# A change to a kernel

A Trainium2 kernel in Tile for eight cores. Each change is traced through the code before it is run; then its result is given, and at the end why.

## The inputs

From the reference program:

~~~python
D_MODEL = 1024
BATCH = 1
SEQ = 128
DEPTH = 2
DEC_BATCH = 1
DEC_SEQ = 512
PAST_LEN = 128
GRID_W = 64
N_MIXERS = 2
N_ATTN_LAYERS = (DEPTH + 1) // 2
N_POOL_LAYERS = DEPTH // 2
HEAD_DIM = 128
N_HEADS = D_MODEL // HEAD_DIM
N_KV_HEADS = N_HEADS // 4
QKV_DIM = (N_HEADS + 2 * N_KV_HEADS) * HEAD_DIM
ROPE_THETA = 10000.0
Q_BLOCK = 128
POOL_WINDOWS = (2, 4, 8, 16)
N_POOL_GROUPS = len(POOL_WINDOWS)
POOL_GROUP_DIM = D_MODEL // N_POOL_GROUPS
N_EXPERTS = 16
CAPACITY_FACTOR = 2
D_FF_EXPERT = D_MODEL
N_MOD = 6
EPS = 1e-6
kernel_name = "hybrid_dit_attn_pool_ecmoe_step"
_drawn_inputs = setup_float32
def setup_float32(seed: int = 0) -> dict:
    key = jax.random.key(0)
    ks = jax.random.split(key, 20)
    f32 = jnp.float32
    nrm = lambda k, shape, s: jax.random.normal(k, shape, f32) * s
    return {
        "x_prompt": nrm(ks[0], (BATCH, SEQ, D_MODEL), 1.0),
        "x_sample": nrm(ks[1], (DEC_BATCH, DEC_SEQ, D_MODEL), 1.0),
        "cache_k": nrm(ks[2], (DEC_BATCH, N_ATTN_LAYERS, PAST_LEN, N_KV_HEADS, HEAD_DIM), 1.0),
        "cache_v": nrm(ks[3], (DEC_BATCH, N_ATTN_LAYERS, PAST_LEN, N_KV_HEADS, HEAD_DIM), 1.0),
        "c": nrm(ks[4], (DEC_BATCH, D_MODEL), 1.0),
        "c_ctx": nrm(ks[5], (D_MODEL,), 1.0),
        "norm1": 1.0 + nrm(ks[6], (DEPTH, D_MODEL), 0.01),
        "norm2": 1.0 + nrm(ks[7], (DEPTH, D_MODEL), 0.01),
        "w_ada": nrm(ks[8], (DEPTH, D_MODEL, N_MOD * D_MODEL), D_MODEL ** -0.5),
        "b_ada": nrm(ks[9], (DEPTH, N_MOD * D_MODEL), 0.01),
        "w_qkv": nrm(ks[10], (N_ATTN_LAYERS, D_MODEL, QKV_DIM), D_MODEL ** -0.5),
        "q_norm": 1.0 + nrm(ks[11], (N_ATTN_LAYERS, HEAD_DIM), 0.01),
        "k_norm": 1.0 + nrm(ks[12], (N_ATTN_LAYERS, HEAD_DIM), 0.01),
        "w_o": nrm(ks[13], (N_ATTN_LAYERS, N_HEADS * HEAD_DIM, D_MODEL), (N_HEADS * HEAD_DIM) ** -0.5),
        "w_pool": nrm(ks[14], (N_POOL_LAYERS, N_POOL_GROUPS, POOL_GROUP_DIM, POOL_GROUP_DIM), POOL_GROUP_DIM ** -0.5),
        "pool_scale": 1.0 + nrm(ks[15], (N_POOL_LAYERS, D_MODEL), 0.1),
        "w_router": nrm(ks[16], (DEPTH, D_MODEL, N_EXPERTS), D_MODEL ** -0.5),
        "w_e_gate": nrm(ks[17], (DEPTH, N_EXPERTS, D_MODEL, D_FF_EXPERT), D_MODEL ** -0.5),
        "w_e_up": nrm(ks[18], (DEPTH, N_EXPERTS, D_MODEL, D_FF_EXPERT), D_MODEL ** -0.5),
        "w_e_down": nrm(ks[19], (DEPTH, N_EXPERTS, D_FF_EXPERT, D_MODEL), D_FF_EXPERT ** -0.5),
    }
def setup_float32(seed=0):
    import zlib
    import numpy as np
    out = dict(_drawn_inputs(seed))
    spreads = {}
    factors = {'norm1': 4.55, 'q_norm': 6.544, 'k_norm': 6.173, 'norm2': 7.172}
    for name, (base, spread) in spreads.items():
        noise = np.random.default_rng([zlib.crc32(name.encode()), seed]).standard_normal(out[name].shape)
        drawn = base * np.exp(spread * noise) if base else spread * noise
        out[name] = __import__('jax').numpy.asarray(drawn.astype(out[name].dtype))
    for name, factor in factors.items():
        out[name] = (out[name] * factor).astype(out[name].dtype)
    return out
def setup_inputs():
    return {k: jnp.asarray(v).astype(jnp.bfloat16) for k, v in setup_float32(0).items()}
~~~

## The kernel

This version passes the check below. Parts that the changes do not touch are left out, as marked.

~~~python
import numpy as np
import concourse.bass as bass
from concourse import mybir
F32 = mybir.dt.float32
F16 = mybir.dt.float16
BF16 = mybir.dt.bfloat16
ALU = mybir.AluOpType
ACTF = mybir.ActivationFunctionType
AX = mybir.AxisListType
ET = mybir.EngineType
G8 = [list(range(8))]
ALL = ("core_a", "core_b", "hbm")
D = 1024
NR = 112
CX = slice(0, 32)
LT = slice(32, 112)
EPS = 1e-6
NW = 7
FLY = 4
def input_shard_spec():
    return {
        "w_ada": (None, None, ALL),
        "b_ada": (None, ALL),
        "w_e_gate": (None, ALL, None, None),
        "w_e_up": (None, ALL, None, None),
        "w_e_down": (None, ALL, None, None),
    }
def row_tokens(c):
    ctx = [*range(16 * c - 8, 16 * c), *range(16 * c + 16, 16 * c + 24), *range(16 * c, 16 * c + 16)]
    lat = [*(64 * c + 4 * p + q for q in range(4) for p in range(16)), *range(64 * c - 8, 64 * c), *range(64 * c + 64, 64 * c + 72)]
    return [(1, t) for t in ctx] + [(0, t) for t in lat]
def tables():
    rope = np.zeros((8, 128, 2 * NR), np.float32)
    sel = np.zeros((8, 128, 5, NR), np.float32)
    pool = np.zeros((8, 128, 4, NR), np.float32)
    inv = 10000.0 ** (-np.arange(32, dtype=np.float64) / 32)
    for c in range(8):
        toks = row_tokens(c)
        for r, (is_ctx, t) in enumerate(toks):
            n = 128 if is_ctx else 512
            ok = 0 <= t < n
            if is_ctx:
                rope[c, :, r] = 1.0
            else:
                ar, ac = (t // 64) * inv, (t % 64) * inv
                rope[c, :, r] = np.concatenate([np.cos(ar), np.cos(ar), np.cos(ac), np.cos(ac)])
                rope[c, :, NR + r] = np.concatenate([-np.sin(ar), np.sin(ar), -np.sin(ac), np.sin(ac)])
            if ok:
                if is_ctx:
                    sel[c, t, 0, r] = 1.0
                else:
                    sel[c, t // 4, 1 + t % 4, r] = 1.0
                for g, w in enumerate((2, 4, 8, 16)):
                    lo, hi = max(t - w // 2, 0), min(t + w - w // 2, n)
                    for k, (kc, kt) in enumerate(toks):
                        if kc == is_ctx and 0 <= kt < n:
                            if lo <= kt < hi:
                                pool[c, k, g, r] += 1.0 / (hi - lo)
                            if kt == t:
                                pool[c, k, g, r] -= 1.0
    p = np.arange(128)
    iota = np.concatenate([1000 + np.arange(64), np.arange(16)]).astype(np.float32)
    core16 = np.concatenate([sel.reshape(8, 128, 5 * NR), pool.reshape(8, 128, 4 * NR), np.broadcast_to(iota, (8, 128, 80))], 2)
    ids = np.stack([4 * p + q for q in range(4)], 1)
    flat = ids.T.reshape(-1)
    ties = [np.where(flat[None, 128 * q :] < ids[:, q : q + 1], -2e-38, 0.0) for q in range(4)]
    ties.append(2e-38 * np.sign(p[None, :] - p[:, None]))
    pick = np.zeros((128, 2, 128), np.float32)
    for j in range(2):
        pick[2 * (p // 16) + j, j, p] = 1.0
    all16 = np.concatenate([*ties, pick.reshape(128, 256)], 1)
    perm = np.zeros((128, 128), np.float32)
    perm[p ^ 32, p] = 1.0
    slotv = np.stack([p % 16, *(1000 + 16 * q + p % 16 for q in range(4))], 1)
    off = np.zeros((128, 5, 2), np.float32)
    for q in range(4):
        off[:, 1 + q] = 1000 + 128 * q + (63.5 if q == 3 else 0)
    mask = np.zeros((128, 2), np.float32)
    mask[LT, 0] = 1
    mask[CX, 1] = 1
    maskt = np.zeros((128, 128), np.float32)
    maskt[0:2] = mask.T
    all32 = np.concatenate([np.eye(128), perm, slotv, off.reshape(128, 10), mask, maskt], 1)
    return core16, all16, all32, rope
def vcol(v, n, t, w):
    return v[:, 4 * n : 4 * n + 4, t : t + 1].broadcast_to([128, 4, w])
def kernel(tc, ins, outs):
    from contextlib import ExitStack
    import ml_dtypes
    nc = tc.nc
    V, A, P, T, S = nc.vector, nc.scalar, nc.gpsimd, nc.tensor, nc.sync
    core16, all16, all32, rope_np = tables()
    SYNC = mybir.DependencyInfo(mybir.DependencyClass.Sync, mybir.DependencyReason.DATA)
    pid = nc.partition_id()
    with ExitStack() as es:
        const = es.enter_context(tc.tile_pool(name="const", bufs=1))
        wpool = es.enter_context(tc.tile_pool(name="wexp", bufs=1))
        banks = ExitStack()
        psum = [es.enter_context(tc.tile_pool(name="psa", bufs=4, space=bass.MemoryType.PSUM))]
        pss = banks.enter_context(tc.tile_pool(name="pss", bufs=2, space=bass.MemoryType.PSUM))
        turn = [0]
        x = const.tile([128, 8, NR], F32, name="x")
        ea = es.enter_context(ExitStack())
        at = ea.enter_context(tc.tile_pool(name="attn", bufs=1))
        es.enter_context(tc.manual_schedule(engines={ET.PE, ET.DVE, ET.Activation, ET.Pool, ET.SP}))
        def ps(dtype=F32):
            turn[0] += 1
            return psum[turn[0] % len(psum)].tile([128, 512 if dtype == F32 else 1024], dtype, name="ps", tag="ps")
        def ps2():
            return pss.tile([128, 1024], F32, name="ps2", tag="ps2")
        flying = []
        def load(out, in_, after=None):
            i = S.dma_start(out=out, in_=in_)
            if after is not None:
                tc.add_manual_dep(i.ins, after.ins.name, SYNC, reason="exchange first")
            if len(flying) >= FLY:
                tc.add_manual_dep(i.ins, flying[-FLY].ins.name, SYNC, reason="few in flight")
            flying.append(i)
            return i
        def const_tab(name, arr, dt, npdt):
            t = const.tile(list(arr.shape), dt, name=name)
            return t, nc.inline_tensor(np.ascontiguousarray(arr.astype(npdt)), name="tab_" + name)
        craw = const.tile([128, 2, 8], BF16, name="craw")
        S.dma_start(out=craw[:, 0, :], in_=ins["c"][0].rearrange("(p k) -> p k", k=8))
        S.dma_start(out=craw[:, 1, :], in_=ins["c_ctx"][:].rearrange("(p k) -> p k", k=8))
        c32, c32d = const_tab("c32", all32, F32, np.float32)
        xb = at.tile([NR, D], BF16, name="xb")
        xs, xp = ins["x_sample"][0], ins["x_prompt"][0]
        xown = xs[bass.ds(pid * 64, 64), :].rearrange("(p q) f -> q p f", q=4)
        A.dma_start(out=xb[32:64, :], in_=xown[0:2])
        A.dma_start(out=xb[64:96, :], in_=xown[2:4])
        A.dma_start(out=xb[16:32, :], in_=xp[bass.ds(pid * 16, 16), :])
        A.dma_start(out=xb[96:104, :], in_=xs[bass.ds(((pid * 8 + 63) & 63) * 8, 8), :])
        badv = at.tile([28, 128], BF16, name="badv")
        P.dma_start(out=badv[0:12, :], in_=ins["b_ada"].rearrange("l (b p) -> (l b) p", p=128))
        P.dma_start(out=xb[0:8, :], in_=xp[bass.ds(((pid * 2 + 15) & 15) * 8, 8), :])
        P.dma_start(out=xb[8:16, :], in_=xp[bass.ds(((pid * 2 + 2) & 15) * 8, 8), :])
        P.dma_start(out=xb[104:112, :], in_=xs[bass.ds(((pid * 8 + 8) & 63) * 8, 8), :])
        A.preload_act_table_set("silu_and_others")
        wada = at.tile([128, 8, 768], BF16, name="wada", tag="wada")
        w0v = ins["w_ada"][0].rearrange("(p k) n -> p k n", k=8)
        S.dma_start(out=wada[:, 0:2, :], in_=w0v[:, 0:2, :])
        S.dma_start(out=c32[:, 0:128], in_=c32d[:, 0:128])
        for h in range(1, 4):
            S.dma_start(out=wada[:, 2 * h : 2 * h + 2, :], in_=w0v[:, 2 * h : 2 * h + 2, :])
        vecs = at.tile([64, 128], BF16, name="vecs")
        P.dma_start(out=badv[12:28, :], in_=ins["norm1"].rearrange("l (b p) -> (l b) p", p=128))
        for a, b, src in ((0, 1, ins["q_norm"]), (1, 2, ins["k_norm"]), (2, 18, ins["norm2"]), (18, 26, ins["pool_scale"])):
            P.dma_start(out=vecs[a:b, :], in_=src.rearrange("l (b p) -> (l b) p", p=128))
            if a == 1:
                P.dma_start(out=c32[:, 128:401], in_=c32d[:, 128:401])
        idf, pmat, slotv, off, mask2, maskt = (c32[:, a:b] for a, b in ((0, 128), (128, 256), (256, 261), (261, 271), (271, 273), (273, 401)))
        rope = at.tile([128, 2, NR], F32, name="rope")
        roped = nc.inline_tensor(np.ascontiguousarray(rope_np.astype(np.float32)), name="ropetab")
        P.dma_start(out=rope[:], in_=roped[bass.ds(pid, 1), :, :].squeeze(0).rearrange("p (a b) -> p a b", a=2))
        wqv = ins["w_qkv"][0].rearrange("(k p) n -> p k n", p=128)
        wkv = wpool.tile([128, 8, D], BF16, name="wkv", tag="we", bufs=NW)
        ckb = at.tile([128, 256], BF16, name="ckb")
        P.dma_start(out=ckb[:], in_=ins["cache_k"][0, 0].rearrange("t h d -> t (h d)"))
        cvb = at.tile([128, 256], BF16, name="cvb")
        P.dma_start(out=cvb[:], in_=ins["cache_v"][0, 0].rearrange("t h d -> t (h d)"))
        eps = const.tile([128, 1], F32, name="eps")
        V.memset(eps[:], EPS)
        ones = const.tile([128, 128], BF16, name="ones")
        V.memset(ones[:], 1.0)
        mhalf = const.tile([128, 1], BF16, name="mhalf")
        V.memset(mhalf[:], -0.5)
        onef = const.tile([128, 128], F32, name="onef")
        V.memset(onef[:], 1.0)
        sil = const.tile([128, 2, 8], F32, name="sil")
        A.activation(out=sil[:], in_=craw[:], func=ACTF.Silu)
        A.preload_act_table_set("natural_log_exp_and_others")
        silT = const.tile([128, 8, 4], BF16, name="silT")
        silv = sil[:].rearrange("p a k -> p k a")
        V.tensor_copy(silT[:, :, 0:2], silv)
        V.tensor_tensor(out=silT[:, :, 2:4], in0=silv, in1=silT[:, :, 0:2], op=ALU.subtract)
        idb = const.tile([128, 128], BF16, name="idb")
        V.tensor_copy(idb[:], idf)
        idh = const.tile([128, 128], F16, name="idh")
        P.tensor_copy(idh[:], idf)
        def rsqrt(out, in_, n):
            A.activation(out=out, in_=in_, func=ACTF.Ln, scale=1.0 / n, bias=eps[0 : in_.shape[0], :])
            A.activation(out=out, in_=out, func=ACTF.Exp, scale=-0.5)
# ... lines 184 to 186 left out
        ss0 = at.tile([NR, 1], F32, name="ss0")
        xnr = wpool.tile([NR, D], F32, name="xnr", tag="we", bufs=NW)
        A.activation(out=xnr[:], in_=xb[:], func=ACTF.Square, accum_out=ss0[:])
        rs0 = at.tile([NR, 1], F32, name="rs0")
        rsqrt(rs0[:], ss0[:], D)
        V.tensor_scalar(out=xnr[:], in0=xb[:], scalar1=rs0[:], scalar2=None, op0=ALU.mult)
        V.tensor_copy(x[:].rearrange("p a b -> p (a b)"), px[:, 0 : 8 * NR])
        def ada_mm(pm, ks):
            for k in ks:
                for b in range(6):
                    T.matmul(pm[:, 4 * b : 4 * b + 4], lhsT=wada[:, k, 128 * b : 128 * b + 128], rhs=silT[:, k, :], start=(k == 0 and b == 0), stop=(k == 7 and b == 5))
        def heads_psum(H, n=NR):
            return ps()[:, 0 : n * H].rearrange("p (a b) -> p a b", b=n)
        def normed_transposed(n):
            pxv = heads_psum(4)
            for k in range(4):
                T.transpose(pxv[:, k, :], xnr[:, 512 * n + 128 * k : 512 * n + 128 * k + 128], idf[0:NR, 0:NR])
            return pxv
        vec = const.tile([128, 54], F32, name="vec")
# ... lines 206 to 213 left out
        def late_vectors():
            pv = ps(BF16)
            T.transpose(pv[:, 0:26], vecs[0:26, :], idb[0:26, 0:26])
            V.tensor_copy(vec[:, 28:54], pv[:, 0:26])
            return pv
        def rope_tables():
            pg = ps()
            T.matmul(pg[:, 0:2], lhsT=pmat, rhs=vec[:, 28:30], start=True, stop=True)
            gp = at.tile([128, 2], F32, name="gp")
            V.tensor_copy(gp[:], pg[:, 0:2])
            for i in (1, 0):
                ct = at.tile([128, NR], F32, name=f"ct{i}")
                st = at.tile([128, NR], F32, name=f"st{i}")
                P.tensor_scalar(out=ct[:], in0=rope[:, 0, :], scalar1=vec[:, 28 + i : 29 + i], scalar2=None, op0=ALU.mult)
                P.tensor_scalar(out=st[:], in0=rope[:, 1, :], scalar1=gp[:, i : i + 1], scalar2=None, op0=ALU.mult)
                tabs[i] = (ct, st)
        tabs = {}
        mods, A1, A2 = [], [], []
        ada_mine = [const.tile([128, 12], F32, name=f"mine{l}") for l in range(2)]
        ada_all = [const.tile([128, 8, 12], F32, name=f"mods{l}") for l in range(2)]
        def ada_send(l, pm, cc, sem):
            pmv = pm[:, 0:24].rearrange("p (b t) -> p b t", t=4)
            mine = ada_mine[l]
            mv = mine[:].rearrange("p (b t) -> p b t", t=2)
            V.tensor_tensor(out=mv, in0=pmv[:, :, 0:2], in1=vec[:, 6 * l : 6 * l + 6].unsqueeze(2).broadcast_to([128, 6, 2]), op=ALU.add)
            i = V.tensor_tensor(out=mv, in0=pmv[:, :, 2:4], in1=mv, op=ALU.add)
            n = cc.remote_dma_broadcast_einops(ada_all[l][:], mine[:], remote_sem=sem, repeat="R p f -> S p R f")
            cc.wait_inc(sem, n, acquire=[ada_all[l][:]])
            return i
        def ada_scales(l, which):
            m = ada_all[l][:].rearrange("p r (b t) -> p (r b) t", t=2)
            if not which:
                mods.append(m)
            at_, v0 = ((8, 12), (32, 30))[which]
            a = const.tile([128, 8, 2], F32, name=f"a{at_}{l}")
            nv = vec[:, v0 + 8 * l : v0 + 8 * l + 8].unsqueeze(2).broadcast_to([128, 8, 2])
            V.scalar_tensor_tensor(out=a[:], in0=m[:, at_ : at_ + 8, :], scalar=1.0, in1=nv, op0=ALU.add, op1=ALU.mult)
            (A2 if which else A1).append(a)
        def warm(n):
            pj = ps()
            for _ in range(n):
                T.matmul(pj[:].rearrange("p (a b) -> p a b", a=4), lhsT=ones[:], rhs=ones[:].unsqueeze(1).broadcast_to([128, 4, 128]), start=True, stop=True)
        V_all = at.tile([128, 5, 256], F16, name="V_all")
        kT = at.tile([128, 8, 2, 2, 80], F16, name="kT")
        with tc.collective(replica_groups=G8, sems=4, shared_outs=[ada_all[0][:], V_all[:], kT[:], ada_all[1][:]]) as cc:
# ... lines 259 to 265 left out
            wq = wpool.tile([128, 8, D], BF16, name="wq", tag="we", bufs=NW)
            for h in range(4):
                load(wq[:, :, 256 * h : 256 * h + 256], wqv[:, :, 256 * h : 256 * h + 256])
            h1 = at.tile([128, 8, NR], F32, name="h1")
            h1T = at.tile([128, 2, 8, NR], F16, name="h1T")
# ... lines 271 to 284 left out
            def projT(pv, w, heads, ks, by_head=False):
                loops = [(i, k) for k in ks for i in range(len(heads))] if not by_head else [(i, k) for i in range(len(heads)) for k in ks]
                for i, k in loops:
                    for hl in range(2):
                        c = heads[i]
                        T.matmul(pv[:, i, :], lhsT=w[:, k, c : c + 128], rhs=h1T[:, hl, k, :], start=(k == 0 and hl == 0 and i == 0), stop=(k == 7 and hl == 1 and i == len(heads) - 1))
            def rotate_pe(pv, H, nm):
                qf = at.tile([128, H, NR], F32, name="qf" + nm, bufs=2)
                A.copy(qf[:], pv)
                prv = heads_psum(H)
                T.matmul(prv, lhsT=pmat, rhs=qf[:], start=True, stop=True)
                return qf, prv
            def rotate_mul(qf, prv, which, H, nm):
                ct, st = tabs[which]
                t1 = at.tile([128, H, NR], F32, name="t1" + nm)
                P.tensor_tensor(out=t1[:], in0=qf[:], in1=ct[:].unsqueeze(1).broadcast_to([128, H, NR]), op=ALU.mult)
                V.tensor_tensor(out=qf[:], in0=prv, in1=st[:].unsqueeze(1).broadcast_to([128, H, NR]), op=ALU.mult)
                V.tensor_tensor(out=qf[:], in0=qf[:], in1=t1[:], op=ALU.add)
            pk = heads_psum(2)
            projT(pk, wkv, [0, 128], range(8))
            kf = at.tile([128, 2, NR], F32, name="qfk")
            A.copy(kf[:], pk)
            sqk = at.tile([128, 2, NR], F32, name="sqk")
            A.activation(out=sqk[:], in_=pk, func=ACTF.Square)
            pv_ = ps()
            def vproj(ks):
                for k in ks:
                    for hl in range(2):
                        T.matmul(pv_[0:NR, 0:256], lhsT=h1T[:, hl, k, :], rhs=wkv[:, k, 256:512], start=(k == 0 and hl == 0), stop=(k == 7 and hl == 1))
# ... lines 314 to 317 left out
            rsk = at.tile([128, 2, NR], F32, name="rsk")
# ... lines 319 to 321 left out
            kTm = at.tile([128, 2, 2, 80], F16, name="kTm")
            V.tensor_copy(kTm[:, :, 0, :], kf[:, :, 16:96])
            ksent = V.tensor_tensor(out=kTm[:, :, 1, :], in0=kf[:, :, 16:96], in1=kTm[:, :, 0, :], op=ALU.subtract)
            n = cc.remote_dma_broadcast_einops(kT[:].rearrange("p r a b c -> p r (a b c)"), kTm[:].rearrange("p a b c -> p (a b c)"), remote_sem=cc.sems[2], repeat="R p f -> S p R f")
            cc.wait_inc(cc.sems[2], n, acquire=[kT[:]])
            lsc = const.tile([128, 1], F32, name="lsc")
            V.memset(lsc[:], float(np.log(128.0 ** -0.5)))
            ML = 107
            A0 = (0, 107, 213)
            qlat = at.tile([128, 2, 8, 80], F16, name="qlat")
            qctx = at.tile([128, 2, 8, 32], F16, name="qctx")
            rq = at.tile([128, 2, 4], F32, name="rq")
            qst = {}
            def q_squares(g, pq):
                sl = at.tile([128, 4, 80], F32, name="sql")
                sc = at.tile([128, 4, 32], F32, name="sqc")
                A.activation(out=sl[:], in_=pq[:, :, LT], func=ACTF.Square)
                A.activation(out=sc[:], in_=pq[:, :, CX], func=ACTF.Square)
                return sl, sc
            def q_pe(g, pq):
                qf, prv = rotate_pe(pq, 4, "q")
                sl, sc = q_squares(g, pq)
                prs = ps()
                slf = sl[:].rearrange("p a b -> p (a b)")
                for t, a in enumerate(A0):
                    T.matmul(prs[0:ML, t : t + 1], lhsT=slf[:, a : a + ML], rhs=onef[:, 0:1], start=True, stop=True)
                T.matmul(prs[:, 3:4], lhsT=sc[:].rearrange("p a b -> p (a b)"), rhs=onef[:, 0:1], start=True, stop=True)
                qst[g] = qf, prv, prs
            def q_post(g):
                qf, prv, prs = qst[g]
                rotate_mul(qf, prv, 0, 4, "q")
            def q_norms(g):
                for rows, cols in ((slice(0, ML), slice(0, 3)), (slice(0, 128), slice(3, 4))):
                    o = rq[rows, g, cols]
                    A.activation(out=o, in_=qst[g][2][rows, cols], func=ACTF.Ln, scale=1.0 / 128, bias=eps[rows, :])
                    A.activation(out=o, in_=o, func=ACTF.Exp, scale=-0.5, bias=lsc[rows, :])
            def q_split(g):
                hs = slice(4 * g, 4 * g + 4)
                qf = qst[g][0]
                A.copy(qlat[:, 0, hs, :], qf[:, :, LT])
                A.copy(qctx[:, 0, hs, :], qf[:, :, CX])
                V.tensor_tensor(out=qlat[:, 1, hs, :], in0=qf[:, :, LT], in1=qlat[:, 0, hs, :], op=ALU.subtract)
                V.tensor_tensor(out=qctx[:, 1, hs, :], in0=qf[:, :, CX], in1=qctx[:, 0, hs, :], op=ALU.subtract)
            def q_heads(g):
                return [512 * g + 128 * i for i in range(4)]
            ckT = at.tile([128, 2, 128], BF16, name="ckT")
# ... lines 368 to 380 left out
            vh = at.tile([NR, 256], F16, name="vh")
            A.copy(vh[:], pv_[0:NR, 0:256])
            n = cc.remote_dma_broadcast_einops(V_all[:], vh[16:96, :], remote_sem=cc.sems[1], repeat="R (q p) f -> S (R p) q f", sizes=dict(q=5))
            cc.wait_inc(cc.sems[1], n, acquire=[V_all[:]])
            q_norms(0)
            wrb = const.tile([128, 2, 8, 16], BF16, name="wrb")
            P.dma_start(out=wrb[:], in_=ins["w_router"].rearrange("l (k p) e -> p l k e", p=128))
            cc16 = const.tile([128, 1088], F16, name="cc16")
            c16d = nc.inline_tensor(np.ascontiguousarray(core16.astype(np.float16)), name="core16")
            P.dma_start(out=cc16[:], in_=c16d[bass.ds(pid, 1), :, :].squeeze(0))
            ca16 = const.tile([128, 1664], BF16, name="ca16")
# ... lines 392 to 397 left out
            oT = at.tile([128, 8, NR], F16, name="oT")
            PT = [at.tile([128, 5, 320], F16, name="pT", bufs=2) for _ in range(2)]
            PC = [at.tile([128, 128], F16, name="pcT", bufs=2) for _ in range(2)]
# ... lines 401 to 417 left out
            def soft_max(i):
                g, t = tiles[i]
                s = st8[i]
                M, w = (128, 128) if t == 3 else (ML, 640)
                mx = at.tile([128, 1], F32, name="mx", bufs=3)
                V.reduce_max(out=mx[0:M], in_=s[0:M, 0:w], axis=AX.X)
                nb = at.tile([128, 1], F32, name="nb", bufs=3)
                rr = rq[0:M, g, t : t + 1]
                V.scalar_tensor_tensor(out=nb[0:M], in0=mx[0:M], scalar=-1.0, in1=rr, op0=ALU.mult, op1=ALU.mult)
                st8[i] = s, nb, rr
            def soft_exp(i):
                g, t = tiles[i]
                s, nb, rr = st8[i]
                M, w = (128, 128) if t == 3 else (ML, 640)
                pe = at.tile([128, 640], F16, name="pe", bufs=3)
                sm = at.tile([128, 1], F32, name="sm", bufs=3)
                A.activation(out=pe[0:M, 0:w], in_=s[0:M, 0:w], func=ACTF.Exp, bias=nb[0:M], scale=rr, accum_out=sm[0:M])
                st8[i] = pe, sm
            RI = [at.tile([128, 448], F32, name="ri")] * 2
            pri = {}
            def transp(i):
                g, t = tiles[i]
                pe, sm = st8.pop(i)
                M, w = (128, 128) if t == 3 else (ML, 640)
                pt = ps(F16)
                ptv = pt[:, 0:640].rearrange("p (a b) -> p a b", a=5)
                for q in range(w // 128):
                    T.transpose(ptv[:, q, 0:M], pe[0:M, 128 * q : 128 * q + 128], idh[0:M, 0:M])
                return ptv
            def inverse(i, sm):
                M = 128 if tiles[i][1] == 3 else ML
                V.reciprocal(out=sm[0:M], in_=sm[0:M])
                dg = at.tile([128, 128], F32, name="dg", bufs=2)
                P.tensor_scalar(out=dg[0:M, 0:M], in0=idf[0:M, 0:M], scalar1=sm[0:M], scalar2=None, op0=ALU.mult)
                return dg
            def keep(i, ptv):
                g, t = tiles[i]
                if t == 3:
                    V.tensor_copy(PC[g][:], ptv[:, 0, :])
                else:
                    a0 = A0[t]
                    A.copy(PT[g][:, 0:3, a0 : a0 + ML], ptv[:, 0:3, 0:ML])
                    V.tensor_copy(PT[g][:, 3:5, a0 : a0 + ML], ptv[:, 3:5, 0:ML])
            def spread(i, dg):
                g, t = tiles[i]
                M = 128 if t == 3 else ML
                c0 = 320 if t == 3 else A0[t]
                if t == 0:
                    pri[g] = ps()
                T.matmul(pri[g][:, c0 : c0 + M], lhsT=onef[0:M, :], rhs=dg[0:M, 0:M], start=True, stop=True)
            def flat(g, c=slice(0, 448)):
                A.copy(RI[g][:, c], pri[g][:, c])
            def pv_mul(g):
                dsl = slice(128 * g, 128 * g + 128)
                po = ps()
                for q in range(5):
                    T.matmul(po[:, 0:320], lhsT=V_all[:, 1 + q, dsl] if q < 4 else cvb[:, dsl], rhs=PT[g][:, q, :], start=(q == 0), stop=(q == 4))
                T.matmul(po[:, 320:448], lhsT=V_all[:, 0, dsl], rhs=PC[g][:], start=True, stop=True)
                return po
            def pv_div(g, po):
                hs = slice(4 * g, 4 * g + 4)
                ri = RI[g]
                V.tensor_tensor(out=oT[:, hs, LT], in0=po[:, 0:320].rearrange("p (a b) -> p a b", a=4), in1=ri[:, 0:320].rearrange("p (a b) -> p a b", a=4), op=ALU.mult)
                V.tensor_tensor(out=oT[:, hs, CX], in0=po[:, 320:448].rearrange("p (a b) -> p a b", a=4), in1=ri[:, 320:448].rearrange("p (a b) -> p a b", a=4), op=ALU.mult)
            scores(0)
            wo = wpool.tile([128, 8, D], BF16, name="wo", tag="we", bufs=NW)
            for h in range(4):
                load(wo[:, 2 * h : 2 * h + 2, :], ins["w_o"][0].rearrange("(k p) n -> p k n", p=128)[:, 2 * h : 2 * h + 2, :], ksent if h == 0 else None)
            wada = at.tile([128, 8, 768], BF16, name="wada", tag="wada")
# ... lines 487 to 490 left out
            def load_columns(l, j, which):
                wexp[l, j, which] = wpool.tile([128, 8, D], BF16, name=f"we{l}{j}{which}", tag="we", bufs=NW)
                src = ins["w_e_" + which][l, j].rearrange("(k p) n -> p k n", p=128)
                for m in range(4):
                    cs = slice(256 * m, 256 * m + 256)
                    load(wexp[l, j, which][:, :, cs], src[:, :, cs])
            def load_expert(l, j, which, after=None, ks=range(8)):
                if (l, j, which) not in wexp:
                    wexp[l, j, which] = wpool.tile([128, 8, D], BF16, name=f"we{l}{j}{which}", tag="we", bufs=NW)
                src = ins["w_e_" + which][l, j].rearrange("(k p) n -> p k n", p=128)
                for i, h in enumerate(ks):
                    load(wexp[l, j, which][:, h, :], src[:, h, :], after if i == 0 else None)
            load_expert(0, 0, "gate")
            load_expert(0, 0, "up")
            wpl = const.tile([128, 4, 2, 256], BF16, name="wpl")
# ... lines 506 to 513 left out
            wf = const.tile([128, 8, 32], F32, name="wf")
            wr = const.tile([128, 2, 8, 16], F32, name="wr")
            knb = at.tile([128, 2, 128], BF16, name="knb")
            kvo = const.tile([128, 2, 256], BF16, name="kvo")
            def router_weights(l, step=None):
                if step in (None, 0):
                    for t in range(2):
                        P.tensor_tensor(out=wf[:, :, 16 * t : 16 * t + 16], in0=wr[:, l, :, :], in1=A2[l][:, :, t : t + 1].broadcast_to([128, 8, 16]), op=ALU.mult)
                if step in (None, 1):
                    wra.append(const.tile([128, 8, 2, 32], F16, name=f"wra{l}", tag="wra"))
                    P.tensor_copy(wra[l][:, :, 0, :], wf[:])
                if step in (None, 2):
                    P.tensor_tensor(out=wra[l][:, :, 1, :], in0=wf[:], in1=wra[l][:, :, 0, :], op=ALU.subtract)
            def router_bias(l):
# ... lines 528 to 530 left out
                bs = const.tile([2, 16], F32, name=f"bs{l}")
# ... lines 532 to 535 left out
                rb = const.tile([NR, 16], F32, name=f"rb{l}")
# ... lines 537 to 539 left out
            def residual(views, gv):
                for n in range(2):
                    b4 = slice(4 * n, 4 * n + 4)
                    for eng, r0, r1, t in ((P, 0, 32, 1), (V, 32, NR, 0)):
                        tmp = const.tile([128, 4, 32 if t else 80], F32, name=f"tmpr{t}", bufs=2)
                        V.tensor_tensor(out=tmp[:], in0=views[n][:, :, r0:r1], in1=vcol(gv, n, t, r1 - r0), op=ALU.mult)
                        eng.tensor_tensor(out=x[:, b4, r0:r1], in0=x[:, b4, r0:r1], in1=tmp[:], op=ALU.add)
                    yield n
            pwv = []
            def out_proj(n, heads):
                for h in heads:
                    for i in range(4):
                        b = 4 * n + i
                        T.matmul(pwv[n][:, i, :], lhsT=wo[:, h, 128 * b : 128 * b + 128], rhs=oT[:, h, :], start=(h == 0 and i == 0), stop=(h == 7 and i == 3))
            dgs = {}
            for i in range(8):
# ... lines 556 to 560 left out
                if i == 7:
                    banks.close()
                    psum.append(es.enter_context(tc.tile_pool(name="psb", bufs=4, space=bass.MemoryType.PSUM)))
# ... lines 564 to 612 left out
        sq = const.tile([128, 8, NR], F16, name="sq")
        def row_stats(res, router=None):
            pts = []
            pr = None if router is None else ps()
            pq = ps()
            def logits(a, n):
                for k in range(4 * n, 4 * n + 4):
                    for b in range(2 - a):
                        T.matmul(pr[0:NR, 0:32], lhsT=xsp[:, a, k, :], rhs=wra[router][:, k, b, :], start=(k == 0 and a == 0 and b == 0), stop=(k == 7 and a == 1))
            def rows(n):
                pt = ps()
                for k in range(4):
                    T.transpose(pt[0:NR, 128 * k : 128 * k + 128], x[:, 4 * n + k, :], idf)
                pts.append(pt)
            xsp = None if router is None else const.tile([128, 2, 8, NR], F16, name="xsp", tag="xsp")
            hp = None if router is not None else fp.tile([NR, D], F16, name="hh", bufs=2)
            for n in res:
                b4 = slice(4 * n, 4 * n + 4)
                if router is not None:
                    A.copy(xsp[:, 0, b4, :], x[:, b4, :])
                if n:
                    V.scalar_tensor_tensor(out=sq[:, b4, :], in0=x[:, b4, :], scalar=2.0 ** -12, in1=x[:, b4, :], op0=ALU.mult, op1=ALU.mult)
                else:
                    A.activation(out=sq[:, b4, :], in_=x[:, b4, :], func=ACTF.Square, scale=2.0 ** -6)
                if router is None:
                    warm(1 + n)
                if router is None:
                    rows(n)
                    (V.tensor_copy if n else A.copy)(hp[:, 512 * n : 512 * n + 512], pts[n][0:NR, :])
                for k in range(4 * n, 4 * n + 4):
                    T.matmul(pq[0:NR, 0:1], lhsT=sq[:, k, :], rhs=ones[:, 0:1], start=(k == 0), stop=(k == 7))
                if router is not None:
                    logits(0, n)
            rs = const.tile([NR, 1], F32, name="rs", bufs=2)
            rsqrt(rs[:], pq[0:NR, 0:1], D / 4096)
            if router is None:
                warm(2)
                return hp, rs
            for n in range(2):
                b4 = slice(4 * n, 4 * n + 4)
                (V if n else P).tensor_tensor(out=xsp[:, 1, b4, :], in0=x[:, b4, :], in1=xsp[:, 0, b4, :], op=ALU.subtract)
                logits(1, n)
            for n in range(2):
                rows(n)
            return pts, rs, pr
        def normed_rows(fp, pts, rs, pr):
            hh = fp.tile([NR, D], F16, name="hh", bufs=2)
            A.activation(out=hh[:, 0:512], in_=pts[0][0:NR, :], func=ACTF.Copy, scale=rs[:])
            i = V.tensor_scalar(out=hh[:, 512:1024], in0=pts[1][0:NR, :], scalar1=rs[:], scalar2=None, op0=ALU.mult)
            return hh, i
# ... lines 663 to 667 left out
        P.dma_start(out=outs[2].rearrange("a b t h d -> (a b t) (h d)"), in_=kvo[:, 0, :])
        P.dma_start(out=outs[3].rearrange("a b t h d -> (a b t) (h d)"), in_=kvo[:, 1, :])
        ea.close()
        fp = es.enter_context(tc.tile_pool(name="ffn", bufs=1))
        def ffn(l, pt_rs, extra):
            h_all = fp.tile([128, 5, D], F16, name="h_all")
            ac = fp.tile([128, 5, 2], F32, name="ac")
            rk_all = fp.tile([128, 5, 8, 2], F16, name="rk_all")
            ya = [fp.tile([128, 5, D], F16, name=f"ya{j}") for j in range(2)]
            with tc.collective(replica_groups=G8, sems=8, shared_outs=[h_all[:], ac[:], rk_all[:], ya[0][:], ya[1][:]]) as cc:
                pts, rs, pr = pt_rs
                lg = fp.tile([NR, 16], F32, name="lg")
                for r, c in ((slice(32, 64), 0), (slice(64, 112), 0), (CX, 16)):
                    V.scalar_tensor_tensor(out=lg[r, :], in0=pr[r, c : c + 16], scalar=rs[r, :], in1=rbias[l][r, :], op0=ALU.mult, op1=ALU.add)
                rm = fp.tile([NR, 1], F32, name="rm")
                V.reduce_max(out=rm[:], in_=lg[:], axis=AX.X, negate=True)
                aff = fp.tile([NR, 16], F32, name="aff")
                rsum = fp.tile([NR, 1], F32, name="rsum")
# ... lines 686 to 688 left out
                n = cc.remote_dma_broadcast_einops(ac[:], aff[16:96, :], remote_sem=cc.sems[0], rearrange="R (q p) (S j) -> S (R p) q j", sizes=dict(q=5, j=2))
                cc.wait_inc(cc.sems[0], n, acquire=[ac[:]])
                hh, hsent = normed_rows(fp, *pt_rs)
                A.preload_act_table_set("silu_and_others")
                n = cc.remote_dma_broadcast_einops(h_all[:], hh[16:96, :], remote_sem=cc.sems[1], repeat="R (q p) f -> S (R p) q f", sizes=dict(q=5))
                cc.wait_inc(cc.sems[1], n, acquire=[h_all[:]])
                if l == 1:
                    load_expert(1, 1, "gate", hsent)
# ... lines 697 to 714 left out
                df = fp.tile([128, 4, 128], F32, name="df")
                sg4 = fp.tile([128, 4, 128], BF16, name="sg4")
# ... lines 717 to 722 left out
                r1 = fp.tile([128, 5, 2], F32, name="r1")
                V.memset(r1[:, 4, :], 0.0)
                cmp = [fp.tile([128, 1152], BF16, name="cmp", bufs=2) for _ in range(2)]
# ... lines 726 to 742 left out
                rk = fp.tile([128, 5, 2], F16, name="rk")
# ... lines 744 to 746 left out
                sx = fp.tile([128, 2, 16], F16, name="sctx")
                V.tensor_tensor(out=sx[:], in0=iotac.unsqueeze(1).broadcast_to([128, 2, 16]), in1=rk[:, 0, :].unsqueeze(2).broadcast_to([128, 2, 16]), op=ALU.is_equal)
                s1 = fp.tile([128, 4, 2, 64], F16, name="slat")
                V.tensor_tensor(out=s1[:].rearrange("p a b c -> p (a b) c"), in0=iotal.unsqueeze(1).broadcast_to([128, 8, 64]), in1=rk[:, 1:5, :].rearrange("p a b -> p (a b)").unsqueeze(2).broadcast_to([128, 8, 64]), op=ALU.is_equal)
                n = cc.remote_dma_broadcast_einops(rk_all[:], rk[:], remote_sem=cc.sems[2], repeat="R p q j -> S p q R j")
                cc.wait_inc(cc.sems[2], n, acquire=[rk_all[:]])
                xeT = fp.tile([128, 8, 2, 80], F16, name="xeT")
                sh2 = mods[l][:, 24:32, :]
# ... lines 755 to 759 left out
                for n in range(2):
                    pg = ps()
                    for b in range(4):
                        c0 = 512 * n + 128 * b
                        for q in range(4):
                            T.matmul(pg[:, 128 * b : 128 * b + 128], lhsT=h_all[:, 1 + q, c0 : c0 + 128], rhs=s1[:, q, :, :].rearrange("p a b -> p (a b)"), start=(q == 0), stop=(q == 3))
                    pgl.append(pg)
                tx = fp.tile([128, 8, 2, 16], F32, name="tx")
                tl = [fp.tile([128, 2, 2, 64], F32, name=f"tl{n}") for n in range(2)]
                V.tensor_tensor(out=tx[:].rearrange("p b j s -> p b (j s)"), in0=pgx[:, 0:256].rearrange("p (b c) -> p b c", b=8), in1=A2[l][:, :, 1:2].broadcast_to([128, 8, 32]), op=ALU.mult)
                V.tensor_tensor(out=xeT[:, :, :, 0:16], in0=tx[:], in1=sh2[:, :, 1:2].unsqueeze(3).broadcast_to([128, 8, 2, 16]), op=ALU.add)
                for n in range(2):
                    b0 = 4 * n
                    V.tensor_tensor(out=tl[n][:].rearrange("p b j s -> p b (j s)"), in0=pgl[n][:, 0:256].rearrange("p (b c) -> p b c", b=2), in1=A2[l][:, b0 : b0 + 2, 0:1].broadcast_to([128, 2, 128]), op=ALU.mult)
                    V.tensor_tensor(out=xeT[:, b0 : b0 + 2, :, 16:80], in0=tl[n][:], in1=sh2[:, b0 : b0 + 2, 0:1].unsqueeze(3).broadcast_to([128, 2, 2, 64]), op=ALU.add)
                    for b in range(2, 4):
                        A.activation(out=xeT[:, b0 + b, :, 16:80], in_=pgl[n][:, 128 * b : 128 * b + 128].rearrange("p (j s) -> p j s", j=2), func=ACTF.Identity, scale=A2[l][:, b0 + b, 0:1], bias=sh2[:, b0 + b, 0:1])
                lo, hi = (16, 96) if l else (0, NR)
                nr = hi - lo
                W = [fp.tile([128, 5, nr], F16, name=f"W{j}") for j in range(2)]
                ra = fp.tile([16, 2, nr], F16, name="ra")
                def token_ranks():
                    p = ps()
                    for q in range(5):
                        T.matmul(p[0:16, 0:nr], lhsT=rk_all[:, q, :, :].rearrange("p a b -> p (a b)"), rhs=sel[:, q, lo:hi], start=(q == 0), stop=(q == 4))
                    T.transpose(p[0:16, 128 : 128 + NR], aff[:], idf[0:NR, 0:NR])
                    A.copy(ra[:, 0, :], p[0:16, 0:nr])
                    A.activation(out=ra[:, 1, :], in_=p[0:16, 128 + lo : 128 + hi], func=ACTF.Copy, scale=16.0)
                def combine_weights():
                    pb = ps()
                    for j in range(2):
                        T.matmul(pb[:, 2 * nr * j : 2 * nr * (j + 1)], lhsT=pick[0:16, j, :], rhs=ra[:].rearrange("p a b -> p (a b)"), start=True, stop=True)
                    wb = fp.tile([128, 2, 2, nr], F32, name="wb")
                    A.copy(wb[:].rearrange("p j a b -> p (j a b)"), pb[:, 0 : 4 * nr])
                    yield
                    for j in range(2):
                        for q in range(5):
                            V.scalar_tensor_tensor(out=W[j][:, q, :], in0=wb[:, j, 0, :], scalar=slotv[:, q : q + 1], in1=wb[:, j, 1, :], op0=ALU.is_equal, op1=ALU.mult)
                        yield
                act = [fp.tile([128, 8, 80], F16, name="act", bufs=2) for _ in range(2)]
                def hidden(j, n, kparts, between=None):
                    pa, pu = ps(), ps()
                    for ks in kparts:
                        for p, which in ((pa, "gate"), (pu, "up")):
                            if p is pu and between:
                                between()
                            w = wexp[l, j, which]
                            for i in range(4):
                                f = slice(128 * (4 * n + i), 128 * (4 * n + i) + 128)
                                for k in ks:
                                    one = len(kparts) == 1
                                    T.matmul(p[:, 80 * i : 80 * i + 80], lhsT=w[:, k, f], rhs=xeT[:, k, j, :], start=(k == 0 and (one or i == 0)), stop=(k == 7 and (one or i == 3)))
                    sg = fp.tile([128, 320], F32, name="sg", bufs=2)
                    A.activation(out=sg[:], in_=pa[:, 0:320], func=ACTF.Silu)
                    V.scalar_tensor_tensor(out=act[j][:, 4 * n : 4 * n + 4, :].rearrange("p a b -> p (a b)"), in0=sg[:], scalar=1.0 / 16, in1=pu[:, 0:320], op0=ALU.mult, op1=ALU.mult)
                def down_cols():
                    wd = wexp[l, 0, "down"]
                    yt = fp.tile([128, 8, 80], F16, name="sg", bufs=2)
                    for n in range(2):
                        py = ps()[:, 0:320].rearrange("p (a b) -> p a b", a=4)
                        for k in range(8):
                            for i in range(4):
                                b = 4 * n + i
                                T.matmul(py[:, i, :], lhsT=wd[:, k, 128 * b : 128 * b + 128], rhs=act[0][:, k, :], start=(k == 0 and i == 0), stop=(k == 7 and i == 3))
                        V.tensor_tensor(out=yt[:, 4 * n : 4 * n + 4, :], in0=py, in1=g2c[l][:, 4 * n : 4 * n + 4, :], op=ALU.mult)
                    return yt
                def send_cols(yt):
                    ye = fp.tile([80, D], F16, name="ye", bufs=2)
                    pt = ps(F16)
                    for b in range(8):
                        T.transpose(pt[0:80, 128 * b : 128 * b + 128], yt[:, b, :], idh[:])
                    got = A.copy(ye[:], pt[0:80, :])
                    if l == 0:
                        load_expert(1, 0, "gate", got, range(4, 8))
                    nn = cc.remote_dma_broadcast_einops(ya[0][:], ye[:], remote_sem=cc.sems[3], repeat="R (q p) f -> S (R p) q f", sizes=dict(q=5))
                    cc.wait_inc(cc.sems[3], nn, acquire=[ya[0][:]])
                def down_rows():
                    wd = wexp[l, 1, "down"]
                    ye = fp.tile([80, D], F16, name="ye", bufs=2)
                    for n in range(2):
                        pys = [ps(), ps()]
                        for ks in (range(4), range(4, 8)) if n == 0 and l == 0 else (range(8),):
                            for i in range(2):
                                c0 = 512 * n + 256 * i
                                for k in ks:
                                    T.matmul(pys[i][0:80, 0:256], lhsT=act[1][:, k, :], rhs=wd[:, k, c0 : c0 + 256], start=(k == 0), stop=(k == 7))
                        for i in range(2):
                            m = 2 * n + i
                            cs = slice(256 * m, 256 * m + 256)
                            last = V.tensor_tensor(out=ye[:, cs], in0=pys[i][0:80, 0:256], in1=g2r[l][:, cs], op=ALU.mult)
                            nn = cc.remote_dma_broadcast_einops(ya[1][:, :, cs], ye[:, cs], remote_sem=cc.sems[4 + m], repeat="R (q p) f -> S (R p) q f", sizes=dict(q=5))
                            cc.wait_inc(cc.sems[4 + m], nn, acquire=[ya[1][:, :, cs]])
                    return last
                K8 = [range(8)]
                gate_cols(l)
# ... lines 855 to 869 left out
                down_rows()
                pzv = [heads_psum(4, nr) for n in range(2)]
                for j in range(2):
                    for n in range(2):
                        for i in range(4):
                            b = 4 * n + i
                            for q in range(5):
                                c = T.matmul(pzv[n][:, i, :], lhsT=ya[j][:, q, 128 * b : 128 * b + 128], rhs=W[j][:, q, :], start=(j == 0 and q == 0 and i == 0), stop=(j == 1 and q == 4 and i == 3))
                        if n == 0:
                            last = c
                    if j == 0:
                        continue
                    if l == 0:
                        load_expert(1, 0, "up", last)
                        warm(2)
                return add_halves(pzv, lo, hi)
        def add_halves(views, lo, hi):
            for n in range(2):
                b4 = slice(4 * n, 4 * n + 4)
                V.tensor_tensor(out=x[:, b4, lo:hi], in0=x[:, b4, lo:hi], in1=views[n], op=ALU.add)
                yield n
        g2r, g2c = {}, {}
        def gate_cols(l):
            g2c[l] = fp.tile([128, 8, 80], F16, name="df")
            for c, t, w in ((slice(0, 16), 1, 16), (slice(16, 80), 0, 64)):
                P.tensor_copy(g2c[l][:, :, c], mods[l][:, 40:48, t : t + 1].broadcast_to([128, 8, w]))
        def gate_rows(l):
            g2r[l] = const.tile([80, D], F16, name="g2r", tag="xsp")
            pt = ps(F16)
            for b in range(8):
                T.transpose(pt[0:80, 128 * b : 128 * b + 128], g2c[l][:, b, :], idh[:])
            A.copy(g2r[l][:], pt[0:80, :])
        g1p = const.tile([128, 8, 2], F32, name="g1p")
        def extra0():
            load_expert(1, 0, "gate", None, range(4))
            ada_scales(1, 0)
            ada_scales(1, 1)
            router_weights(1)
            P.tensor_tensor(out=g1p[:], in0=mods[1][:, 16:24, :], in1=vec[:, 46:54].unsqueeze(2).broadcast_to([128, 8, 2]), op=ALU.mult)
            yield
            bias = router_bias(1)
            next(bias)
            yield
            next(bias)
            yield
        def extra1():
            for _ in range(3):
                yield
        res = ffn(0, pt_rs, extra0())
        load_expert(1, 0, "down")
        hp, rs = row_stats(res)
        pms = fp.tile([NR, 4, NR], F16, name="pms")
        V.tensor_scalar(out=pms[:], in0=poolm[0:NR], scalar1=rs[:], scalar2=None, op0=ALU.mult)
        dT = fp.tile([128, 8, NR], F16, name="dT")
# ... lines 924 to 935 left out
                for k in range(2):
                    T.matmul(ppv[n][:, i, :], lhsT=wpl[:, g, k, 128 * m : 128 * m + 128], rhs=dT[:, 2 * g + k, :], start=(k == 0), stop=(k == 1))
        warm(4)
        pt_rs = row_stats(residual(ppv, g1p[:]), 1)
        res = ffn(1, pt_rs, extra1())
        xo = fp.tile([80, D], BF16, name="hh", bufs=2)
        fin = fp.tile([128, 5, D], BF16, name="h_all")
        lat_o = outs[1][0].rearrange("(c q) f -> c q f", q=4)
        with tc.collective(replica_groups=G8, sems=2, shared_outs=[fin[:]]) as cc:
            for n in res:
                cs = slice(512 * n, 512 * n + 512)
                pt = ps()
                for k in range(4):
                    T.transpose(pt[0:80, 128 * k : 128 * k + 128], x[:, 4 * n + k, 16:96], idf)
                A.copy(xo[:, cs], pt[0:80, :])
                nn = cc.remote_dma_broadcast_einops(fin[:, :, cs], xo[:, cs], remote_sem=cc.sems[n], repeat="R (q p) f -> S (R p) q f", sizes=dict(q=5))
                cc.wait_inc(cc.sems[n], nn, acquire=[fin[:, :, cs]])
            for n in range(2):
                cs = slice(512 * n, 512 * n + 512)
                A.dma_start(out=outs[0][0][:, cs], in_=fin[:, 0, cs])
                S.dma_start(out=lat_o[:, :, cs], in_=fin[:, 1:5, cs])
~~~

## The check

Each version is built for the chip and then run in the instruction-level simulator with its race detector on. The run must end, and the outputs must be finite and agree with the reference within bounds. A version can fail by a data race, a semaphore race, a deadlock, NaN or inf, wrong values, a read of memory that it has not written, or a refusal by the build. The simulator fills memory that was never written with NaN and refuses most reads of bytes that still belong to an earlier tile. Tile gives a tile its slot at its first write; tiles of one tag take their slots in the order in which the code first writes them, while other ready work may be reordered; a deadlock over slots is found when the kernel is built. The race detector takes semaphore waits and drains, with what follows from them, as order. Queue order serves between TensorE's matmuls and transposes, except in the row-tile case below; on another engine it does not order a compute instruction's write after an earlier compute instruction's read, whatever the distance. It also counts as data races, when nothing orders them, two engines on one PSUM bank and 32-partition quadrant, reads included; two matmuls from different row tiles of one tiling mode into one bank and quadrant; and two Pool instructions in which different Q7 cores both read or both write the same 16 partitions, the cores being counted from each operand's start partition. A wait on an engine's compute instruction covers its earlier compute instructions. Most reads of SBUF or PSUM bytes last written under another tensor's name are refused, padding included.

## Change 1, to the kernel above

~~~diff
--- before.py
+++ after.py
@@ -87,6 +87,7 @@
 def kernel(tc, ins, outs):
     from contextlib import ExitStack
     import ml_dtypes
+    from concourse.libnrt import CoreAddress, get_dma_mask_from_physical, logical_to_physical_core_id
     nc = tc.nc
     V, A, P, T, S = nc.vector, nc.scalar, nc.gpsimd, nc.tensor, nc.sync
     core16, all16, all32, rope_np = tables()
@@ -830,7 +831,7 @@
                         T.transpose(pt[0:80, 128 * b : 128 * b + 128], yt[:, b, :], idh[:])
                     got = A.copy(ye[:], pt[0:80, :])
                     if l == 0:
-                        load_expert(1, 0, "gate", got, range(4, 8))
+                        load_expert(1, 0, "gate", got, range(4, 7))
                     nn = cc.remote_dma_broadcast_einops(ya[0][:], ye[:], remote_sem=cc.sems[3], repeat="R (q p) f -> S (R p) q f", sizes=dict(q=5))
                     cc.wait_inc(cc.sems[3], nn, acquire=[ya[0][:]])
                 def down_rows():
@@ -880,14 +881,22 @@
                     if j == 0:
                         continue
                     if l == 0:
-                        load_expert(1, 0, "up", last)
+                        load_expert(1, 0, "gate", last, range(7, 8))
+                        load_expert(1, 0, "up")
                         warm(2)
-                return add_halves(pzv, lo, hi)
+                return add_final(pzv) if l else add_halves(pzv, lo, hi)
         def add_halves(views, lo, hi):
             for n in range(2):
                 b4 = slice(4 * n, 4 * n + 4)
                 V.tensor_tensor(out=x[:, b4, lo:hi], in0=x[:, b4, lo:hi], in1=views[n], op=ALU.add)
                 yield n
+        def add_final(views):
+            xf = const.tile([128, 8, 80], F32, name="xf", tag="xsp")
+            for n in range(2):
+                b4 = slice(4 * n, 4 * n + 4)
+                V.tensor_tensor(out=xf[:, b4, 0:64].rearrange("f b (p q) -> f b p q", q=4), in0=x[:, b4, 32:96].rearrange("f b (q p) -> f b p q", q=4), in1=views[n][:, :, 16:80].rearrange("f b (q p) -> f b p q", q=4), op=ALU.add)
+                V.tensor_tensor(out=xf[:, b4, 64:80], in0=x[:, b4, 16:32], in1=views[n][:, :, 0:16], op=ALU.add)
+                yield n, xf
         g2r, g2c = {}, {}
         def gate_cols(l):
             g2c[l] = fp.tile([128, 8, 80], F16, name="df")
@@ -912,7 +921,10 @@
             yield
             next(bias)
             yield
+        fins = []
         def extra1():
+            fins.append(wpool.tile([80, 8, D], BF16, name="fin", tag="we", bufs=NW))
+            P.memset(fins[0][:].bitcast(F32), 0.0)
             for _ in range(3):
                 yield
         res = ffn(0, pt_rs, extra0())
@@ -939,18 +951,26 @@
         pt_rs = row_stats(residual(ppv, g1p[:]), 1)
         res = ffn(1, pt_rs, extra1())
         xo = fp.tile([80, D], BF16, name="hh", bufs=2)
-        fin = fp.tile([128, 5, D], BF16, name="h_all")
-        lat_o = outs[1][0].rearrange("(c q) f -> c q f", q=4)
+        fin = fins[0]
         with tc.collective(replica_groups=G8, sems=2, shared_outs=[fin[:]]) as cc:
-            for n in res:
-                cs = slice(512 * n, 512 * n + 512)
+            for n, xf in res:
                 pt = ps()
                 for k in range(4):
-                    T.transpose(pt[0:80, 128 * k : 128 * k + 128], x[:, 4 * n + k, 16:96], idf)
-                A.copy(xo[:, cs], pt[0:80, :])
-                nn = cc.remote_dma_broadcast_einops(fin[:, :, cs], xo[:, cs], remote_sem=cc.sems[n], repeat="R (q p) f -> S (R p) q f", sizes=dict(q=5))
-                cc.wait_inc(cc.sems[n], nn, acquire=[fin[:, :, cs]])
+                    c = slice(128 * k, 128 * k + 128)
+                    T.transpose(pt[0:80, c], xf[:, 4 * n + k, :], idf)
+                A.copy(xo[:, 512 * n : 512 * n + 512], pt[0:80, :])
+            for arm in tc.SwitchCoreId([ET.Pool], n=128):
+                rank = arm.logical % 8
+                phys = [logical_to_physical_core_id(arm.logical - rank + r) for r in range(8)]
+                masks = [get_dma_mask_from_physical(q, phys[0]) for q in phys]
+                to = CoreAddress.from_physical(phys[0])
+                for n in range(2):
+                    cs = slice(512 * n, 512 * n + 512)
+                    cc.remote_dma(fin[:, rank, cs], xo[:, cs], remote_sem=cc.sems[n], pid=to.pnc, routing_id=to.rid, dma_engine_mask=masks[rank])
+                if rank == 0:
+                    for n in range(2):
+                        cc.wait_inc(cc.sems[n], sum(m.bit_count() for m in masks), acquire=[fin[:, :, 512 * n : 512 * n + 512]])
             for n in range(2):
                 cs = slice(512 * n, 512 * n + 512)
-                A.dma_start(out=outs[0][0][:, cs], in_=fin[:, 0, cs])
-                S.dma_start(out=lat_o[:, :, cs], in_=fin[:, 1:5, cs])
+                A.dma_start(out=outs[0][0].rearrange("(c p) f -> p c f", c=8)[:, :, cs], in_=fin[64:80, :, cs])
+                S.dma_start(out=outs[1][0].rearrange("(c p) f -> p c f", c=8)[:, :, cs], in_=fin[0:64, :, cs])
~~~

### Trace

1. The diff, hunk by hunk.
 - Import: `CoreAddress`, `get_dma_mask_from_physical`, `logical_to_physical_core_id`.
 - `send_cols`: the gate load of layer 1 covers `range(4, 7)`, not `range(4, 8)`.
 - End of `ffn`: gate row 7 loads after `last`; `up` follows without an explicit `after`; layer 1 returns `add_final(pzv)`.
 - `add_final`: new `xf` [128,8,80] F32 in tag `xsp`, written from `x` and PSUM.
 - `extra1`: new `fin` [80,8,D] BF16 in tag `we`, zeroed by Pool.
 - Tail: the old `fin` under `h_all` and its broadcasts go. Transposes read `xf`; each core sends `xo` to one rank; only rank 0 waits; the output views change.

2. Is every row of `wexp[1,0,"gate"]` still loaded? `extra0` loads `range(4)`, `send_cols` 4, 5, 6, and the end of layer 0 row 7. That is 0..7, each once. Row 7 lands under the same tile name, so the layer-1 matmuls that read `w[:, k, f]` with k=7 depend on it.

3. Can the new order on SP stall for ever? Row 7 waits on `last`, the n=0 combine matmul with j=1. That needs `ya`, `W` and layer-0 weights, whose loads stand earlier. The `up` loads come behind row 7 on SP, and `flying[-4]` points only backwards. No edge points forward.

4. Tag `we`, seven slots. Visible names: `wkv`, `xnr`, `wq`, `wo` (4), six layer-0 expert tiles (10 in all), six of layer 1, and `fin`: 17. Even as the 17th, `fin` needs ten tiles released, exactly the tiles up to the end of layer 0. Their last readers are layer-0 matmuls, before `ffn(1)` begins. In layer 1, six weights plus `fin` make seven, so no weight waits for `fin` to die, whichever is written first. Exact positions of some loads are left out, but the count holds in any of those orders. Size: 8·1024·2 = 16,384 bytes per partition, equal to a weight tile, so no growth.

5. Who writes `fin` before it is read? `P.memset(fins[0][:].bitcast(F32), 0.0)` covers partitions 0..79 and all 8·512 words: SBUF, legal on Pool. The lines that advance `extra` are left out; `extra1` keeps three yields like `extra0`, and the memset sits before its first yield. The first `next` therefore fills `fins`, before `fin = fins[0]`.

6. `xf` in tag `xsp`, const pool with one buffer. Earlier holders are `xsp` (2·8·112·2 = 3584 bytes) and `g2r` (2048 bytes); `xf` takes 8·80·4 = 2560, so the slot does not grow. `g2r[1]` is last read in `down_rows` of layer 1, through `in1=g2r[l][:, cs]`. `add_final` is a generator that first runs at `for n, xf in res`, after those reads were traced, so the slot's release can precede the first write of `xf`. The slot cannot deadlock.

7. Indices of `add_final`. `row_tokens` puts token 64c+4p+q at row 32+16q+p. `x[:, b4, 32:96]` is read as `(q p) -> p q` with q=4, and `xf[:, b4, 0:64]` is written as `(p q)`, so position 4p+q receives row 32+16q+p. First: position 0, row 32, token 64c. Middle: position 6 (p=1,q=2), row 65, token 64c+6. Last: position 63, row 95. With `lo`=16 the PSUM view has 80 columns: 16:80 are rows 32..95 and 0:16 are rows 16..31, the own context tokens. The shapes are [128,4,16,4] on all three operands. One input is PSUM and one SBUF, within the VectorE limit of one PSUM tensor input.

8. PSUM in the tail. `pzv[0]` and `pzv[1]` are separate tiles, and each `pt` is a full-bank tile from `ps()`. The transposes read `xf[:, 4n+k, :]`, 128×80, into `pt[0:80, c]`, 128 columns each, four filling 512. Every column of `xf` for that n was written in the two adds just before the `yield`, so no unwritten byte is read. `A.copy` evacuates `pt[0:80, :]` after its four transposes; two live tiles do not share a bank.

9. The sends. After both n trips, each arm issues two `cc.remote_dma` calls: `xo[:, cs]` [80,512] into `fin[:, rank, cs]`. Rank r owns its middle index, so eight senders write disjoint bytes. Could one arrive before rank 0's memset finishes? `shared_outs=[fin[:]]` names the buffer at the collective's entry, after the memset was traced, so readiness of `fin` depends on it. Arms are traced with Pool alone, and `xo` is written by `A.copy` under the same tile name before them.

10. Semaphore counts. Semaphore n on rank 0 receives from all eight ranks, itself included. Rank r sends with `masks[r]`; the wait is `sum(m.bit_count() for m in masks)`. If each engine in a mask posts one increment, as the Trainium skill describes for the engines of a DMA, the wait is met only when all eight have landed. Halves use `cc.sems[0]` and `cc.sems[1]`, so one half cannot fill the other's count. On ranks 1..7 neither semaphore is incremented and neither is awaited: no hang there. The exact accounting of `remote_dma` is not printed.

11. The final reads. `acquire=[fin[:, :, 512 * n : 512 * n + 512]]` in rank 0's arm covers what the two DMAs per half read, and those DMAs stand after the switch. `fin[0:64]` goes to `(c p) f` with p=512/8=64: row 64c+p matches step 7. `fin[64:80]` goes with p=16: token 16c+p, matching `xf` 64:80. Both cover all eight ranks.

12. What do ranks 1..7 write? Their `fin` holds only zeros, so their `outs[0]` and `outs[1]` are finite zeros. Previously every core wrote the full result. Is that wrong? No printed line says whether the outputs are read from rank 0 or from every core. The zero memset keeps those cores' reads defined, and serves no other purpose if rank 0's copy is the result. This remains the open risk.

13. Removed waits: the old per-half broadcast waits guarded the old `fin`, whose reads are now guarded by rank 0's waits. `xo` is not rewritten after the sends.

14. Weighing: no certain fault appears. The riskiest new access is rank 0's read of `fin`, closed by the `cc.wait_inc` over all eight masks with its `acquire`. The remaining danger is wrong values, if outputs of ranks 1..7 are compared. The forecast is that it will pass.

Verdict before the run: it passes the check (chance of passing: 70 in 100).

### Result

The version passed the check.

## Why change 1 passed

A near version read memory that it had not written, or went out of bounds:

~~~text
concourse.bass_interp.WorkerFailure: Worker process crashed during simulation: 2 (exit code 1), 3 (exit code 1), 4 (exit code 1), 6 (exit code 1), 7 (exit code 1), 8 (exit code 1)
Worker 2 raised RuntimeError: Attempt to read data for sbuf tensor fin_2726 (id: 233) accessed memory that's potentially conflicting with
- we01down_1120 (line 500, id: 146)
(The other workers' errors are in this exception's `raised`, and on stderr.)
~~~

From that version to this one:

~~~diff
--- before.py
+++ after.py
@@ -922,5 +922,8 @@
             next(bias)
             yield
+        fins = []
         def extra1():
+            fins.append(wpool.tile([80, 8, D], BF16, name="fin", tag="we", bufs=NW))
+            P.memset(fins[0][:].bitcast(F32), 0.0)
             for _ in range(3):
                 yield
@@ -949,5 +952,5 @@
         res = ffn(1, pt_rs, extra1())
         xo = fp.tile([80, D], BF16, name="hh", bufs=2)
-        fin = wpool.tile([80, 8, D], BF16, name="fin", tag="we", bufs=NW)
+        fin = fins[0]
         with tc.collective(replica_groups=G8, sems=2, shared_outs=[fin[:]]) as cc:
             for n, xf in res:
~~~

The easiest place to break is the final read of `fin` on ranks 1..7. Every arm sends to rank 0 only: `to = CoreAddress.from_physical(phys[0])`. Yet every core then runs `A.dma_start(... in_=fin[64:80, :, cs])` and `S.dma_start(... in_=fin[0:64, :, cs])`. On seven cores no sender ever fills those bytes.

`P.memset(fins[0][:].bitcast(F32), 0.0)` keeps this right: it writes all 80 partitions and 8·1024 BF16 values under the name `fin`, and `fin = fins[0]` makes the tail read that tile.

The near version took a fresh `wpool.tile([80, 8, D], ... name="fin")` after `ffn(1, ...)` and had no memset. Its message says a read of `fin_2726` met bytes "potentially conflicting with" `we01down_1120`, an earlier tile of tag `we`. Workers 2, 3, 4, 6, 7 and 8 are listed; only worker 2's error is printed. Worker 1 is likely rank 0, whose `fin` eight senders fill completely; why worker 5 is missing is not stated.

The rule is the check's: most reads of bytes that still belong to an earlier tile are refused. On rank 0, `cc.wait_inc(..., acquire=[fin[:, :, ...]])` makes the later reads wait for all eight masks' increments. This was a simulator run; nothing on a chip was run.

The trace in hindsight. The forecast was right. Step 5 decided it, with step 12's remark that the memset "keeps those cores' reads defined". Step 14 credits rank 0's wait instead; the near version failed on six workers, likely all of them cores that receive nothing.

One sentence of step 10 is false: "On ranks 1..7 neither semaphore is incremented and neither is awaited". The arms announce different totals, so the join pads the other arms up to the largest, and on every rank a reader of `fin` after the join waits for it. Step 1's "only rank 0 waits" is false for the same reason.

The result settles step 12's doubt: zero outputs on ranks 1..7 did not fail the comparison. It also settles step 10's open count: the announced sum was met. Step 5 rested on left-out lines that advance `extra`; step 10's one increment per mask bit was a guess.

To carry over. When a broadcast to all cores becomes a send to one, check on every other core who writes the receive buffer, under its own name, before the final DMAs read it.
